# A change to a kernel

A Trainium2 kernel in raw Bass for eight cores. Each change is traced through the code before it is run; then its result is given, and at the end why.

## The inputs

From the reference program:

~~~python
D_MODEL = 1024
BATCH = 1
SEQ = 1024
DEPTH = 2
GRID_W = 64
CTX_LEN = 256
CONV_WIDTH = 512
CONV_K = 3
N_HEADS = 8
N_KV_HEADS = 2
GROUP = N_HEADS // N_KV_HEADS
HEAD_DIM = 64
ATTN_WIDTH = N_HEADS * HEAD_DIM
KV_WIDTH = N_KV_HEADS * HEAD_DIM
WINDOW = 128
BLOCK = 128
ROPE_THETA = 10000.0
ROPE_FREQS = HEAD_DIM // 4
EPS = 1e-6
NEG = -1e30
IN_COLS = 4 * CONV_WIDTH + 2 * ATTN_WIDTH + 2 * KV_WIDTH + 2 * D_MODEL
kernel_name = "hybrid_conv_swa_dit_block"
_drawn_inputs = setup_inputs
def setup_inputs(seed: int = 0) -> dict:
    key = jax.random.key(seed)
    ks = jax.random.split(key, 14)
    nrm = jax.random.normal
    f32 = jnp.float32
    return {
        "x": nrm(ks[0], (BATCH, SEQ, D_MODEL), f32),
        "c": nrm(ks[1], (BATCH, D_MODEL), f32),
        "ctx": nrm(ks[2], (BATCH, CTX_LEN, D_MODEL), f32),
        "c_ctx": nrm(ks[3], (D_MODEL,), f32),
        "norm_w": 1.0 + 0.02 * nrm(ks[4], (DEPTH, D_MODEL), f32),
        "w_mod": nrm(ks[5], (DEPTH, D_MODEL, 3 * D_MODEL), f32) * (0.5 * D_MODEL ** -0.5),
        "b_mod": 0.01 * nrm(ks[6], (DEPTH, 3 * D_MODEL), f32),
        "w_in": nrm(ks[7], (DEPTH, D_MODEL, IN_COLS), f32) * D_MODEL ** -0.5,
        "conv_w": nrm(ks[8], (DEPTH, CONV_K, CONV_WIDTH), f32) * CONV_K ** -0.5,
        "w_a_out": nrm(ks[9], (DEPTH, CONV_WIDTH, D_MODEL), f32) * CONV_WIDTH ** -0.5,
        "w_b_out": nrm(ks[10], (DEPTH, ATTN_WIDTH, D_MODEL), f32) * ATTN_WIDTH ** -0.5,
        "attn_sink": 0.5 * nrm(ks[11], (DEPTH, N_HEADS), f32),
        "w_o": nrm(ks[12], (DEPTH, D_MODEL, D_MODEL), f32) * D_MODEL ** -0.5,
        "final_norm_w": 1.0 + 0.02 * nrm(ks[13], (D_MODEL,), f32),
    }
def setup_inputs(seed=0):
    import zlib
    import numpy as np
    out = dict(_drawn_inputs(seed))
    spreads = {}
    factors = {'ctx': 5.613, 'norm_w': 7.302, 'b_mod': 6.476, 'attn_sink': 8.0, 'final_norm_w': 2.742}
    for name, (base, spread) in spreads.items():
        noise = np.random.default_rng([zlib.crc32(name.encode()), seed]).standard_normal(out[name].shape)
        drawn = base * np.exp(spread * noise) if base else spread * noise
        out[name] = __import__('jax').numpy.asarray(drawn.astype(out[name].dtype))
    for name, factor in factors.items():
        out[name] = (out[name] * factor).astype(out[name].dtype)
    return out
~~~

## The kernel

This version passes the check below. Parts that the changes do not touch are left out, as marked.

~~~python
import concourse.bass as bass
import numpy as np
from concourse import mybir
from contextlib import ExitStack
F32 = mybir.dt.float32
F32R = mybir.dt.float32r
BF16 = mybir.dt.bfloat16
ACT = mybir.ActivationFunctionType
ALU = mybir.AluOpType
AX = mybir.AxisListType
CORES = 8
D, SEQ, CTX, DEPTH, GRID_W = 1024, 1024, 256, 2, 64
CONV, CONV_K, HEADS, KV_HEADS, HD = 512, 3, 8, 2, 64
ATT, BLK, EPS, NEG = HEADS * HD, 128, 1e-6, -1e30
SCALE = HD ** -0.5
P = 128
KT = D // P
CT = CONV // P
PAIRS = HEADS // 2
BANK = 512
# ... lines 21 to 27 left out
WIN = 5 * BLK
LAT = 3 * BLK
MAIN = LAT + 2
OUTER = WIN - MAIN
HALF = OUTER // 2
STORE = MAIN + CTX
MIX = LAT + CTX
KEYS = WIN + CTX
# ... lines 36 to 40 left out
V_CW = V_BM + DEPTH * 3 * KT
V_FN = V_CW + DEPTH * CONV_K * CT
# ... lines 43 to 45 left out
GATES, LATE = KT // 2, 3 * KT
V_ALL = V_SEL + 4 * GATES
RAW = 4
WS = 3
# ... lines 50 to 58 stand in the diff
LAST_LATE = 2
FREE_MID = 3
M_ORDER = [(d, n) for d in range(KT - 2) for n in range(2)] + [(d, n) for n in range(2) for d in (KT - 2, KT - 1)]
class Part:
# ... lines 63 to 68 stand in the diff
        self.kind, self.layer, self.i, self.split = kind, layer, i, split
        self.parts = []
# ... lines 71 to 80 left out
        self.n, self.tiles, self.group = n, tiles, group
# ... lines 82 to 90 left out
    def early(self):
        return self.n < KT
# ... lines 93 to 96 left out
        self.n, self.layer, self.pair, self.block = n, layer, pair, block
        lat = block < CTX_BLK
        self.keys = ([block - 1, block, block + 1] if lat else []) + [CTX_BLK, CTX_BLK + 1]
# ... lines 100 to 105 left out
        self.part = Part(2 * BLK)
class Plan:
# ... lines 108 to 112 left out
    def new_tile(self, kind, layer, i, split=False):
# ... lines 114 to 116 left out
    def pair(self, layer, a, b, size=1):
        if not self.groups or len(self.groups[-1].pairs) == self.groups[-1].size:
            self.groups.append(Group(len(self.groups), size))
        tiles = [self.new_tile("mod", layer, a), self.new_tile("mod", layer, b)]
# ... lines 121 to 124 left out
        t = self.new_tile(kind, layer, i, layer == 0 or kind in "vk")
        lead = False
        if kind in "vk":
# ... lines 128 to 131 left out
        elif kind in ("wa", "wb"):
# ... lines 133 to 136 left out
        elif kind in ("C", "U"):
# ... lines 138 to 140 left out
        t.parts = [Part(*span) for span in spans]
# ... lines 142 to 149 left out
    def build(self):
        it = self.items
        due = []
        for layer in range(DEPTH):
# ... lines 154 to 192 left out
            def queries(pair):
                slots = self.tile("q", layer, pair)
                return slots, [("stack", slots[0][1], n) for n in range(len(slots))]
            if layer == 0:
                k, v = self.tile("k", 0, 0), self.tile("v", 0, 0)
# ... lines 198 to 219 stand in the diff
                it += [("stack", keys, 2), ("vturn", 0)] + stacks
                fill(3)
# ... lines 222 to 270 left out
                    self.late.append(self.new_tile("mod", 1, j))
# ... lines 272 to 291 left out
    def place_late(self):
        it = self.items
        first = it.index(("silu",)) + 1
# ... lines 295 to 304 left out
        for j, (t, s) in enumerate(passes):
            t.passes.append(j)
# ... lines 307 to 312 stand in the diff
        self.raw_before = {}
        for n, item in enumerate(self.items):
# ... lines 315 to 327 left out
            if item[0] == "slot":
                item[1].ends = n
                if item[1].begins is None:
# ... lines 331 to 336 stand in the diff
                    part.s, part.bank, part.off, with_.frees = with_.s, with_.bank, with_.w, False
                elif item[0] == "slot" and (item[1].layer, item[1].kind, item[1].i) == (0, "q", 0):
                    part.s, part.bank, slots = slots, BANKS + item[2], slots + 1
                else:
                    part.s, part.bank, part.turn = slots, ring % BANKS, ring // BANKS
# ... lines 342 to 348 stand in the diff
                if t.kind == "wo":
                    part.square, squares = squares, squares + 1
# ... lines 351 to 353 left out
                if t.kind in ("Z", "zb"):
# ... lines 355 to 361 stand in the diff
                part = self.find("wo", 0, KT - 1).parts[item[2]]
# ... lines 363 to 366 left out
        self.split = [t for t in self.tiles if t.split]
# ... lines 368 to 370 left out
        at = {}
# ... lines 372 to 383 stand in the diff
                after, low = placed[t.u]
# ... lines 385 to 399 left out
        early = {t.raw for group in self.groups if group.early() for t in group.tiles()}
# ... lines 401 to 431 left out
    def last(self, kind, layer, i=None, n=-1):
        return [t for t in self.tiles if t.kind == kind and t.layer == layer
                and i in (None, t.i)][-1].parts[n]
    def find(self, kind, layer, i):
        return next(t for t in self.tiles if (t.kind, t.layer, t.i) == (kind, layer, i))
def norm_parts(layer):
    if layer == 0:
        return [("x", 0, MAIN, 0), ("x", MAIN, CTX, MAIN), ("o", 0, OUTER, STORE)]
    return [("x", 1, LAT, 1), ("x", MAIN, CTX, MAIN)]
# ... lines 441 to 446 left out
def build(nc, plan, xa_in, vec_in, sil_in, cos_in, sin_in, mask_in, wt, out):
    stack = ExitStack()
    with stack:
        def sb(name, shape, dt=F32):
            return stack.enter_context(nc.sbuf_tensor(name, shape, dt))
# ... lines 452 to 459 left out
        ident, ident_b, ones = sb("ident", [P, P]), sb("ident_b", [P, P], BF16), sb("ones", [P, P])
        mask = sb("mask", [P, 6, BLK], BF16)
        cos_s, sin_s = sb("cos_s", [P, WIN]), sb("sin_s", [P, WIN])
        eps = sb("eps", [P, 1])
        vec = sb("vec", [P, V_ALL])
        silu_t, silu_p = sb("silu_t", [P, 2 * KT]), sb("silu_p", [P, KT, SHIFTS + ROWS])
# ... lines 466 to 471 stand in the diff
            sb(n, [P, 2, 2]) for n in ("mx", "negm", "sinkin", "sinkexp", "rsum", "rden"))
# ... lines 473 to 479 stand in the diff
        mid, kS, v_all, silu_b = (z6[n] for n in ("mid", "kS", "v_all", "silu_b"))
        z5 = zone([("early", [P, EARLY, KT * P], F32)], [("fourth", [P, 2, KT * P], F32R)],
                  [("szb", [P, PAIRS, MIX], F32)])
        early, fourth, szb = z5["early"], z5["fourth"], z5["szb"]
# ... lines 484 to 504 left out
        yS, xa, yf, h_own, x_own = (z1[n] for n in ("yS", "xa", "yf", "h_own", "x_own"))
        vraw, k_raw, k_shuf, k_out, m = (z1[n] for n in ("vraw", "k_raw", "k_shuf", "k_out", "m"))
        hO, mask_f, prob, pt, q_st, tanh_b, x1 = (
            z3[n] for n in ("hO", "mask_f", "prob", "pt", "q_st", "tanh_b", "x1"))
        acc, sq, hf = (z4[n] for n in ("acc", "sq", "hf"))
        cbs, cus, cvs, ths = ([z4[n], z1[n + "1"]] for n in ("cb", "cu", "cv", "th"))
        pp = stack.enter_context(nc.psum_tensor("pp", [P, BANKS, BANK], F32))
        pS = stack.enter_context(nc.psum_tensor("pS", [P, 3 * BANK], F32))
        pM = stack.enter_context(nc.psum_tensor("pM", [P, BANK], F32))
        def sem(name):
            return stack.enter_context(nc.semaphore(name))
        def sems(name, n):
            return [sem(f"{name}{i}") for i in range(n)]
        const_ready, vec_got, tab_got, silu_tanh, silu_ready, mask_ready, nsink_ready, half_bias = (
            sem(n) for n in ("const_ready", "vec_got", "tab_got", "silu_tanh", "silu_ready",
                             "mask_ready", "nsink_ready", "half_bias"))
        silu_got, late_tanh, late_silu, late_sum = (
            sem(n) for n in ("silu_got", "late_tanh", "late_silu", "late_sum"))
        x_got = sems("x_got", XCHUNKS)
# ... lines 524 to 526 left out
        slot_read = sems("slot_read", BANKS + 2)
        row_done, rows_kept, mod_done, modv_ready, moda_ready, modg_ready, own_t, own_ready = (
            sem(n) for n in ("row_done", "rows_kept", "mod_done", "modv_ready", "moda_ready", "modg_ready",
                             "own_t", "own_ready"))
        sq_ready, sqv_ready, sq_used, sq_added, sum_done, rms_ready, rstd_ready, spread_done, acc_ready = (
            sem(n) for n in ("sq_ready", "sqv_ready", "sq_used", "sq_added", "sum_done", "rms_ready", "rstd_ready",
# ... lines 533 to 538 stand in the diff
        v_turned, v_hi, v_lo = sem("v_turned"), sem("v_hi"), sem("v_lo")
        scores_done, mx_ready, negm_ready, sinkin_ready, exp_done, den_ready, rden_ready, p_ready = (
            sem(n) for n in ("scores_done", "mx_ready", "negm_ready", "sinkin_ready", "exp_done",
# ... lines 542 to 544 left out
        tanh_done, pads_zero, conv_step, y_hi, y_lo = (
            sem(n) for n in ("tanh_done", "pads_zero", "conv_step", "y_hi", "y_lo"))
# ... lines 547 to 550 left out
        def wait(eng, s, value):
            if value > 0:
                eng.wait_ge(s, value)
        def wait_summed(eng, part):
            eng.wait_ge(mm_done, part.s + 1)
        def wait_read(eng, part):
# ... lines 557 to 564 stand in the diff
            else:
                eng.wait_ge(kv_ready, part.kv + 1)
# ... lines 567 to 585 left out
            return 2 * i
# ... lines 587 to 607 stand in the diff
        def raw_tile(t):
# ... lines 609 to 649 left out
        def rope_places(t, part):
            if t.kind == "k":
                at = part.pos - CTX if part.src == "o" else part.pos
                places = [(k_raw, part.pos), (k_shuf, at), (k_out, at)]
            else:
                places = [(tensor, part.pos) for tensor in (q_raw, q_shuf, q_out)]
            if part.rope is None:
                places = places[:1]
            return [tensor[:, at:at + part.w] for tensor, at in places]
# ... lines 659 to 670 left out
        def key_cols(t, part):
            if part.src == "o":
                return [(0, 0, HALF), (HALF, HALF + MAIN, HALF)]
            if part.col == MAIN:
                return [(0, WIN, CTX)]
            return [(0, HALF + part.col, part.w)]
# ... lines 677 to 685 left out
        def _(sp):
            def load(t):
# ... lines 688 to 690 left out
                elif t.slot >= RAW + MORE + EARLY and plan.after_attention(t, before):
                    wait_summed(sp, x_av[0])
                    if t.slot >= RAW + MORE + EARLY + FREE_MID:
                        sp.wait_ge(late_sum, plan.passes)
                elif before:
# ... lines 696 to 706 stand in the diff
                    sp.dma_start(mask_f[:], mask_in).then_inc(tab_got, 16)
            for h in range(2):
                sp.wait_ge(out_ready, h + 1)
# ... lines 710 to 713 left out
        def _(pool):
            for t, value in ((silu_p, 0.0), (ident, 0.0), (ident_b, 0.0), (ones, 1.0), (eps, EPS)):
                pool.memset(t[:], value).then_inc(const_ready, 1)
            pool.wait_ge(const_ready, 3)
            for mat in (ident, ident_b):
# ... lines 719 to 724 stand in the diff
                for t in plan.split_after.get(n, []):
                    if t.ws_before() is not None:
                        wait_used(act, plan.split[t.ws_before()])
                    wait_raw(act, t)
                    act.activation(halves(t, 0), raw_tile(t), ACT.Copy).then_inc(w_hi, 1)
            def wait_roped(t, part):
# ... lines 731 to 737 stand in the diff
                    act.wait_ge(scores_done, steps_before(1, 0))
# ... lines 739 to 747 left out
            def stack_q(t, part):
                wait_roped(t, part)
# ... lines 750 to 756 stand in the diff
                act.activation(q_st[HD:P, 1, cols], r[HD:P], ACT.Copy).then_inc(st_hi, 1)
# ... lines 758 to 768 left out
            for at, item in enumerate(plan.items):
                kind = item[0]
                if kind == "silu":
                    act.wait_ge(silu_got, 16)
                    act.activation(tanh_b[:], silu_b[:], ACT.Tanh, scale=0.5).then_inc(late_tanh, 1)
                    act.wait_ge(late_silu, 1)
# ... lines 775 to 781 stand in the diff
                    wait(act, sq_used, k - 2)
                    act.activation(to, xa[:, k, :], ACT.Square).then_inc(sq_ready, 1)
                elif kind == "stat":
                    layer, n = item[1:]
# ... lines 786 to 798 stand in the diff
                elif kind == "own":
                    for k in range(KT):
                        act.wait_ge(own_t, k + 1)
                        act.activation(h_own[:, k, :], h_own[:, k, :], ACT.Identity,
                                       bias=modv[:, 1, k, 0:1]).then_inc(own_ready, 1)
# ... lines 804 to 809 left out
                elif kind == "modk":
# ... lines 811 to 813 left out
                    act.activation(modv[:, 0, k, :], pM[:, 4 * k:4 * k + 2], ACT.Identity,
# ... lines 815 to 829 stand in the diff
                    wait_summed(act, plan.find("wo", 0, KT - 1).parts[part])
                    if (part, k0) == (1, 0):
                        wait_read(act, plan.find("wo", 0, KT - 1).parts[0])
                        act.activation(x_own[:], x1[:, :, OWN:OWN + BLK], ACT.Copy).then_inc(x_kept, 1)
                    _, col, w, _ = norm_parts(layer)[part]
# ... lines 835 to 839 left out
                elif kind == "shift":
                    act.wait_ge(modv_ready, list(plan.mods_before).index(("modv", 1, 0, 3 * KT)) + 1)
                    wait_summed(act, plan.find("wo", 0, KT - 1).parts[0])
                    for s, col in enumerate((0, MAIN - 1)):
                        last = act.activation(hS[:, 0, :, col], modv[:, 1, 0:KT, s], ACT.Copy)
                    last.then_inc(shift_hi, 1)
# ... lines 846 to 852 stand in the diff
                        act.activation(to, to, ACT.Identity, bias=kv_bias[:, part.kv:part.kv + 1])\
# ... lines 854 to 974 left out
        def _(dve):
# ... lines 976 to 982 stand in the diff
                dve.tensor_tensor(shuf, shuf, sin_s[:, rope_cols(t, part)], ALU.mult).then_inc(rope_sin, 1)
                dve.wait_ge(rope_cos, part.rope + 1)
                dve.wait_ge(rope_sin, part.rope + 1)
                dve.tensor_tensor(after, after, shuf, ALU.add).then_inc(rope_out, 1)
# ... lines 987 to 1008 left out
            def low(t):
                dve.wait_ge(w_hi, t.u + 1)
                dve.tensor_tensor(halves(t, 1), raw_tile(t), halves(t, 0).bitcast(F32), ALU.subtract)\
                    .then_inc(w_lo[t.ws()], 1)
# ... lines 1013 to 1015 left out
            def scaled(layer, part, k, to):
                name, col, w, a = norm_parts(layer)[part]
                s = 1 if col == MAIN else 0
                dve.scalar_tensor_tensor(out=to[:, 0:w],
                                         in0=x1[:, k, col:col + w] if layer else xa[:, k, a:a + w],
                                         scalar=mod_a[:, layer, k, s:s + 1], in1=acc[:, a:a + w],
                                         op0=ALU.mult, op1=ALU.mult).then_inc(xn_ready, 1)
# ... lines 1023 to 1030 left out
            def lowered(layer, part, k, h):
                name, col, w, _ = norm_parts(layer)[part]
                s = 1 if col == MAIN else 0
                to = hS if name == "x" else hO
                dve.wait_ge(hh_ready, norm_before(layer, part, k) + 1)
                dve.scalar_tensor_tensor(out=to[:, 1, k, col:col + w], in0=h[:, 0:w],
                                         scalar=modv[:, layer, k, s:s + 1],
                                         in1=to[:, 0, k, col:col + w].bitcast(F32),
                                         op0=ALU.add, op1=ALU.subtract).then_inc(hl_ready, 1)
# ... lines 1040 to 1083 left out
            for at, item in enumerate(plan.items):
# ... lines 1085 to 1101 left out
                elif kind == "square" and item[1] == KT - 1:
                    k = item[1]
                    dve.wait_ge(x_got[k // XK], 16)
# ... lines 1105 to 1134 stand in the diff
                    group = list(plan.mods_before).index(item) + 1
                    if layer:
# ... lines 1137 to 1193 left out
                elif kind == "rope":
                    rope(item[1], item[1].parts[item[2]])
                elif kind == "slot":
# ... lines 1197 to 1203 stand in the diff
                        dve.tensor_tensor(kv_place(t, part), src(part), acc[:, part.col:part.col + part.w], ALU.mult)\
                            .then_inc(kv_scaled, 1)
# ... lines 1206 to 1356 left out
        def _(pe):
            def open_part(part):
# ... lines 1359 to 1365 stand in the diff
                elif t.kind == "q" and layer and t.i == 0:
# ... lines 1367 to 1423 left out
            for item in plan.items:
                kind = item[0]
                if kind == "row":
                    pair, group = item[1], item[1].group
# ... lines 1428 to 1433 stand in the diff
                        for k in range(KT):
                            g = k % GROUPS
# ... lines 1436 to 1441 left out
                elif kind == "modsum":
                    group = item[1]
                    tiles = group.tiles()
                    pe.wait_ge(rows_kept, group.n + 1)
                    wait(pe, modv_ready, group.sum_after)
                    at = 4 * group.n if group.early() else 2 * (tiles[0].layer * 3 * KT + tiles[0].i)
                    pe.matmul(pM[:, at:at + 2 * len(tiles)], rows_s[:], vec[:, V_SEL:V_SEL + 2 * len(tiles)],
# ... lines 1449 to 1491 stand in the diff
                    wait_added(pe, 0, KT - 1, n)
# ... lines 1493 to 1497 left out
                        project(*item[1:])
# ... lines 1499 to 1505 stand in the diff
                        for n, b in enumerate(blocks[4 * r:4 * r + 4]):
                            at = r * BANK + n * BLK
# ... lines 1508 to 1562 left out
    tokens = np.concatenate([np.arange(HALF, HALF + MAIN), np.arange(HALF), np.arange(HALF + MAIN, WIN)])
# ... lines 1564 to 1592 left out
    plan = Plan()
# ... lines 1594 to 1600 left out
        kind, layer, i = t.kind, t.layer, t.i
        if kind in ("wa", "wb"):
# ... lines 1603 to 1616 left out
    for core in range(CORES):
        win = padded[core * BLK:core * BLK + WIN]
        tokens = np.concatenate([win[HALF:HALF + MAIN], ctx[0], win[:HALF], win[HALF + MAIN:]])
# ... lines 1620 to 1630 left out
~~~

## The check

Each version is built for the chip and then run in the instruction-level simulator with its race detector on. The run must end, and the outputs must be finite and agree with the reference within bounds. A version can fail by a data race, a semaphore race, a deadlock, NaN or inf, wrong values, a read of memory that it has not written, or a refusal by the build. The simulator fills memory that was never written with NaN and refuses most reads of bytes that still belong to an earlier tile.

## Change 1, to the kernel above

~~~diff
--- before.py
+++ after.py
@@ -50,9 +50,13 @@
 MORE = 2 * WS
 BANKS = 4
 EARLY = 2
-XCHUNKS = 4
+XCHUNKS = KT
 XK = KT // XCHUNKS
 GROUPS, ROWS = 4, 32
+SQ_POOL = (1, 3, 5)
+X_AFTER = {("k", 0): (0,), ("mod", 1): (1, 2), ("mod", 2): (3,), ("mod", 3): (4, 5), ("mod", 4): (6, 7)}
+FIRSTS = 8
+SPREAD_K = 6
 SHIFTS = 4 * GATES - 2
 CHUNK = KEYS // GROUPS
 MID = 5
@@ -63,6 +67,7 @@
     def __init__(self, w, src=None, col=None, pos=None):
         self.w, self.src, self.col, self.pos = w, src, col, pos
         self.rope = self.stack = self.kv = None
+        self.pre, self.first = 0, None
         self.off, self.frees, self.turn, self.lead, self.n = 0, True, 0, 0, w
 class Tile:
     def __init__(self, kind, layer, i, split):
@@ -198,22 +203,27 @@
                 slots, stacks = queries(0)
                 keys = k[0][1]
                 early = [self.pair(0, j, KT + j) for j in range(KT)]
-                def rows_at(j):
-                    return [("row", early[j])] if j < KT else []
+                def rows(j):
+                    return [("row", early[j])]
                 def summed(j):
-                    return [("modsum", early[j].group), ("modk", j), ("norm0", j)] if j < KT else []
-                def first(kind, j):
-                    return [("first", kind, j)]
-                it += [("square", j) for j in range(KT)]
-                it += [("stat", 0, 0), ("rstd", 0, 0), ("table",)] + rows_at(0) + [("spread",)] + summed(0)
-                it += first("k", 0) + rows_at(1) + summed(1) + rows_at(2) + first("k", 1) + summed(2)
-                it += first("v", 0) + first("v", 1) + rows_at(3) + first("k", 2) + summed(3) + first("v", 2)
-                it += first("q", 0) + rows_at(4) + first("q", 1) + summed(4) + first("k", 3) + first("q", 2)
-                it += first("v", 3) + rows_at(5) + first("q", 3)
-                for j in range(4, KT):
-                    it += summed(j + 1) + first("k", j)
-                    it += first("v", j) + rows_at(j + 2) + first("q", j) if j < KT - 1 else first("q", j) + first("v", j)
-                it += k + slots + v + [("stack", keys, 0)]
+                    return [("modsum", early[j].group), ("modk", j), ("pre", j)]
+                def first(kinds, j):
+                    return [("first", kind, j) for kind in kinds]
+                def square(*js):
+                    return [("square", j) for j in js]
+                def norms(*js):
+                    return [("norm0", j) for j in js]
+                it += rows(0) + summed(0) + square(0) + first("kv", 0)
+                it += rows(1) + summed(1) + square(1) + first("kv", 1) + square(2) + first("q", 0) + first("q", 1)
+                it += rows(2) + summed(2) + first("kv", 2) + square(3) + first("q", 2)
+                it += rows(3) + summed(3) + first("k", 3) + square(4) + first("v", 3) + square(5) + first("q", 3)
+                it += rows(4) + summed(4) + first("k", 4) + square(6) + first("v", 4) + square(7) + first("q", 4)
+                it += [("stat", 0, 0), ("rstd", 0, 0), ("table",)] + rows(5) + summed(5) + first("k", 5)
+                it += [("spread", 0)] + first("v", 5) + [("spread", 1)] + first("q", 5) + rows(6) + summed(6) + norms(0)
+                it += first("k", 6) + rows(7) + first("v", 6) + summed(7) + norms(1, 2) + first("q", 6)
+                it += first("k", 7) + norms(3, 4) + first("qv", 7) + norms(5, 6)
+                it += norms(7) + k + slots + v + [("pads",)]
+                it += [("frope", t, n) for t, n in ((keys, 0), (keys, 2), (slots[0][1], 0))] + [("stack", keys, 0)]
                 fill(1)
                 it.append(("stack", keys, 1))
                 fill(1)
@@ -307,6 +317,7 @@
         self.passes = len(passes)
     def number(self):
         squares = adds = kvs = 0
+        firsts = 0
         slots = ring = ropes = stacks = splits = tanhs = 0
         self.mods_before = {}
         self.th_tiles = []
@@ -331,6 +342,9 @@
                     item[1].begins = n
             if item[0] in ("slot", "av"):
                 part = item[1].part if item[0] == "av" else item[1].parts[item[2]]
+                if item[0] == "slot" and item[1].layer == 0 and (item[1].kind in "vk" or (item[1].kind, item[1].i) == ("q", 0)):
+                    part.first, firsts = firsts, firsts + 1
+                    part.pre = (3 if item[1].kind == "q" else 2) if item[2] == 0 else 0
                 shared = item[0] == "slot" and item[1].layer == 0 and item[1].kind in "vk"
                 if shared and item[2] == 2:
                     with_ = item[1].parts[1]
@@ -342,7 +356,7 @@
                     slots, ring = slots + 1, ring + 1
             if item[0] == "slot":
                 t, part = item[1], item[1].parts[item[2]]
-                if t.kind in "kq" and (part.src == "o" or part.col != MAIN) and part.lead == 0:
+                if t.kind in "kq" and (part.src == "o" or part.col != MAIN) and part.lead == 0 and part.first is None:
                     part.rope, ropes = ropes, ropes + 1
                 if t.layer and t.kind in "vk":
                     part.kv, kvs = kvs, kvs + 1
@@ -355,7 +369,7 @@
                     part.tanh, tanhs = tanhs, tanhs + 1
                     if item[2] == 0:
                         self.th_tiles.append(t)
-            if item[0] == "rope":
+            if item[0] in ("rope", "frope"):
                 part = item[1].parts[item[2]]
                 part.rope, ropes = ropes, ropes + 1
             if item[0] == "added" and item[1] == 0:
@@ -372,12 +386,12 @@
         for n, item in enumerate(self.items):
             if item[0] == "modsum":
                 at["modsum", item[1].n] = n
-            elif item[0] in ("modk", "norm0"):
+            elif item[0] in ("modk", "pre"):
                 at[item] = n
             elif item[0] == "stack" and item[1].layer == 0 and item[1].i == 0:
                 at["stack", item[1].kind, item[2]] = n
-        placed = [(at["modk", 0], None), (at["norm0", 1], at["norm0", 1]), (at["norm0", 2], at["norm0", 2]),
-                  (at["norm0", 6], at["norm0", 6]), (at["stack", "k", 0], at["stack", "k", 0]),
+        placed = [(at["modk", 0], None), (at["pre", 0], at["pre", 0]), (at["pre", 1], at["pre", 1]),
+                  (at["pre", 6], at["pre", 6]), (at["stack", "k", 0], at["stack", "k", 0]),
                   (at["stack", "k", 2], at["stack", "k", 2]), (at["stack", "q", 1], at["stack", "q", 1])]
         for t in self.split:
             if t.u < len(placed):
@@ -466,6 +480,7 @@
         rows_s = sb("rows_s", [P, P])
         late_s = sb("late_s", [P, LATE, 2])
         kv_bias = sb("kv_bias", [P, 4])
+        f_bias, f_last = sb("f_bias", [P, 6]), sb("f_last", [P, FIRSTS])
         modv, mod_a = sb("modv", [P, DEPTH, 3 * KT, 2]), sb("mod_a", [P, DEPTH, KT, 2])
         nsink, nw_b = sb("nsink", [P, DEPTH * HEADS]), sb("nw_b", [P, 2, KT])
         mx, negm, sinkin, sinkexp, rsum, rden = (
@@ -473,7 +488,7 @@
         raw = sb("raw", [P, RAW, KT * P])
         z0 = zone([("more", [P, MORE, KT * P], F32)], [("ws", [P, WS, 2, KT * P], F32R)])
         more, ws = z0["more"], z0["ws"]
-        hS = sb("hS", [P, 2, KT, STORE], F32R)
+        hS = sb("hS", [P, 2, KT, STORE + 2], F32R)
         z6 = zone([("mid", [P, MID, KT * P], F32)],
                   [("mid_", [P, FREE_MID, KT * P], F32), ("silu_b", [P, 2 * D], F32)],
                   [("kS", [P, 2, KV_HEADS, KEYS], F32R), ("v_all", [P, KEYS // BLK, KV_HEADS, P], F32R)])
@@ -533,6 +548,8 @@
                              "spread_done", "acc_ready"))
         rest_ready, shift_hi, shift_lo, kv_scaled, kv_ready = (
             sem(n) for n in ("rest_ready", "shift_hi", "shift_lo", "kv_scaled", "kv_ready"))
+        s0_hi, s0_lo, ph_ready, pl_ready, blk_done, f_scaled, f_ready, sqp_ready = (
+            sem(n) for n in ("s0_hi", "s0_lo", "ph_ready", "pl_ready", "blk_done", "f_scaled", "f_ready", "sqp_ready"))
         xn_ready, hh_ready, hl_ready = (sem(n) for n in ("xn_ready", "hh_ready", "hl_ready"))
         rope_cos, rope_shuf, rope_sin, rope_out, st_hi, st_lo = (
             sem(n) for n in ("rope_cos", "rope_shuf", "rope_sin", "rope_out", "st_hi", "st_lo"))
@@ -557,8 +574,33 @@
             eng.wait_ge(slot_read[part.bank], part.turn + 1)
         def src(part):
             if part.bank >= BANKS:
-                return pS[:, (part.bank - BANKS) * BANK:(part.bank - BANKS) * BANK + part.w]
-            return pp[:, part.bank, part.off + part.lead:part.off + part.lead + part.w]
+                at = (part.bank - BANKS) * BANK + part.pre
+                return pS[:, at:at + part.w]
+            at = part.off + part.lead + part.pre
+            return pp[:, part.bank, at:at + part.w]
+        def first_bank(part):
+            bank = pS[:, (part.bank - BANKS) * BANK:(part.bank - BANKS + 1) * BANK] if part.bank >= BANKS \
+                else pp[:, part.bank, :]
+            if part.src == "o":
+                return bank[:, part.off:part.off + OUTER], hO, slice(0, OUTER)
+            if part.col == MAIN:
+                return bank[:, 0:CTX], hS, slice(MAIN + 2, MAIN + 2 + CTX)
+            return bank[:, 0:MAIN + 2], hS, slice(0, MAIN + 2)
+        def first_places(t, part):
+            if t.kind == "v":
+                return [(vraw[:, b:b + w], a, w) for a, b, w in key_cols(t, part)]
+            return [(rope_places(t, part)[0], 0, part.w)]
+        def first_bias(t, part):
+            at = 2 * "kqv".index(t.kind) + (1 if part.col == MAIN else 0)
+            return f_bias[:, at:at + 1]
+        def wait_taken(eng, part):
+            if part.first is None:
+                wait_kv(eng, part)
+            else:
+                eng.wait_ge(f_ready, part.first + 1)
+        def pre_parts(k):
+            return [(hS, slice(2, 2 + MAIN), slice(0, MAIN), 0), (hS, slice(2 + MAIN, 2 + STORE), slice(MAIN, STORE), 1),
+                    (hO, slice(0, OUTER), slice(STORE, KEYS), 0)]
         def wait_kv(eng, part):
             if part.kv is None:
                 wait_read(eng, part)
@@ -587,21 +629,23 @@
         YB = 2 * CT
         def m_before(layer, d, n):
             return M_ORDER.index((d, n)) if layer == 0 else 2 * KT + d
-        SQUARES = KT - 1
+        SQUARES = KT - 1 - len(SQ_POOL)
         def sq_before(layer, j, n):
             return SQUARES + plan.find("wo", layer, j).parts[n].square
         def wait_added(eng, layer, j, n):
             eng.wait_ge(sq_added, plan.find("wo", layer, j).parts[n].added + 1)
         def norm_before(layer, part, k):
-            return 3 * k + part if layer == 0 else 3 * KT + part * KT + k
+            return 2 * k + part if layer == 0 else 2 * KT + part * KT + k
         def h_of(part):
             return hO if part.src == "o" else hS
         def squares(k):
             return acc[:] if k % 3 == 2 else sq[:, k % 3]
         def grouped():
             return sq[:, 1, CHUNK:2 * CHUNK]
+        def spread_to(g):
+            return pM[:, 2 * P:2 * P + CHUNK] if g % 2 else pS[:, 2 * BANK:2 * BANK + CHUNK]
         def rows_of(group):
-            return pS[:, 2 * BANK:2 * BANK + P] if group.early() else pM[:, P:2 * P]
+            return pM[:, P:2 * P]
         STATS = {0: 1, 1: 2, 2: 1}
         def stat_before(layer):
             return sum(STATS[n] for n in range(layer))
@@ -696,11 +740,11 @@
                     wait_raw_free(sp, before)
                 sp.dma_start(raw_tile(t), wt[t.raw]).then_inc(raw_got[t.slot], 16)
             sp.dma_start(vec[:], vec_in).then_inc(vec_got, 16)
-            for n in range(XCHUNKS):
-                k = slice(n * XK, (n + 1) * XK)
-                sp.dma_start(xa[:, k], xa_in[:, k]).then_inc(x_got[n], 16)
             for t in plan.tiles:
                 load(t)
+                if t.layer == 0 and (t.kind == "k" or t.kind == "mod" and KT <= t.i < 2 * KT):
+                    for k in X_AFTER.get((t.kind, t.i % KT), ()):
+                        sp.dma_start(xa[:, k], xa_in[:, k]).then_inc(x_got[k], 16)
                 if t.raw == plan.tables_after:
                     sp.dma_start(cos_s[:], cos_in).then_inc(tab_got, 16)
                     sp.dma_start(sin_s[:], sin_in).then_inc(tab_got, 16)
@@ -719,6 +763,10 @@
                 pool.affine_select(out=mat[:], in_=mat[:], compare_op=ALU.not_equal, fill=1.0,
                                    base=0, pattern=[[-1, P]], channel_multiplier=1)\
                     .then_inc(const_ready, 1)
+            for k in SQ_POOL:
+                pool.wait_ge(x_got[k], 16)
+                wait(pool, sq_used, k - 2)
+                pool.tensor_tensor(squares(k), xa[:, k, :], xa[:, k, :], ALU.mult).then_inc(sqp_ready, 1)
         @block.scalar
         def _(act):
             def split_after(n):
@@ -731,7 +779,7 @@
                 if part.rope is not None:
                     act.wait_ge(rope_out, part.rope + 1)
                 else:
-                    wait_kv(act, part)
+                    wait_taken(act, part)
             def stack_k(t, part):
                 wait_roped(t, part)
                 if t.layer:
@@ -750,7 +798,7 @@
                 wait(act, scores_done, steps_before(t.layer, 0 if t.layer else t.i))
                 if t.layer:
                     act.wait_ge(x_kept, 1)
-                    act.wait_ge(hl_ready, 5 * KT)
+                    act.wait_ge(hl_ready, 4 * KT)
                 cols = mix(part)
                 r = roped(t, part)
                 act.activation(q_st[0:HD, 0, cols], r[0:HD], ACT.Copy)
@@ -775,7 +823,7 @@
                     act.dma_start(x1[:], xa_in[:, :, 0:STORE]).then_inc(x1_got, 16)
                 elif kind == "square":
                     k = item[1]
-                    if k == KT - 1:
+                    if k == KT - 1 or k in SQ_POOL:
                         continue
                     act.wait_ge(x_got[k // XK], 16)
                     to = squares(k)
@@ -786,13 +834,13 @@
                     a, w = stat_parts(1)[n] if layer else (0, CHUNK)
                     act.wait_ge(const_ready, 7)
                     act.wait_ge(sum_done, stat_before(layer) + n + 1)
-                    act.activation(acc[:, a:a + w] if layer else grouped(), pS[:, n * BANK:n * BANK + w], ACT.Sqrt,
+                    bank = n if layer else 2
+                    act.activation(acc[:, a:a + w] if layer else grouped(), pS[:, bank * BANK:bank * BANK + w], ACT.Sqrt,
                                    bias=eps[:, 0:1], scale=1.0 / D).then_inc(rms_ready, 1)
                 elif kind == "spread":
-                    for h in range(2):
-                        act.wait_ge(spread_done, h + 1)
-                        act.activation(acc[:, 2 * h * CHUNK:2 * (h + 1) * CHUNK].rearrange("p (g t) -> p g t", g=2),
-                                       pp[:, 2 * h:2 * h + 2, 0:CHUNK], ACT.Copy, scale=1.0 / ROWS)\
+                    for g in (2 * item[1], 2 * item[1] + 1):
+                        act.wait_ge(spread_done, g + 1)
+                        act.activation(acc[:, g * CHUNK:(g + 1) * CHUNK], spread_to(g), ACT.Copy, scale=1.0 / ROWS)\
                             .then_inc(acc_ready, 1)
                 elif kind == "table":
                     act.preload_act_table(ACT.Exp)
@@ -815,15 +863,25 @@
                                    bias=vec[:, V_BM + k:V_BM + k + 1], scale=0.5)
                     act.activation(mod_a[:, 0, k, :], pM[:, 4 * k + 2:4 * k + 4], ACT.Identity,
                                    bias=nw_b[:, 1, k:k + 1], scale=nw_b[:, 0, k:k + 1]).then_inc(modv_ready, 1)
+                elif kind == "pre":
+                    k = item[1]
+                    act.wait_ge(modv_ready, k + 1)
+                    act.wait_ge(x_got[k], 16)
+                    act.activation(hS[:, 0, k, 0:2], modv[:, 0, k, :], ACT.Copy).then_inc(s0_hi, 1)
+                    for to, cols, tokens, s in pre_parts(k):
+                        act.activation(to[:, 0, k, cols], xa[:, k, tokens], ACT.Copy, scale=mod_a[:, 0, k, s:s + 1])\
+                            .then_inc(ph_ready, 1)
                 elif kind == "norm0":
                     k = item[1]
-                    act.wait_ge(modv_ready, k + 1)
-                    for part in range(3):
-                        name, col, w, _ = norm_parts(0)[part]
-                        s = 1 if col == MAIN else 0
+                    if k < KT - 1:
+                        act.wait_ge(blk_done, k + 1)
+                    else:
+                        wait_summed(act, plan.find("v", 0, 0).parts[-1])
+                    for part in range(2):
+                        _, col, w, _ = norm_parts(0)[part]
                         act.wait_ge(xn_ready, norm_before(0, part, k) + 1)
-                        act.activation((hS if name == "x" else hO)[:, 0, k, col:col + w], hf[:, part, 0:w],
-                                       ACT.Identity, bias=modv[:, 0, k, s:s + 1]).then_inc(hh_ready, 1)
+                        act.activation(hS[:, 0, k, col:col + w], hf[:, (2 * k + part) % 4, 0:w], ACT.Identity,
+                                       bias=modv[:, 0, k, part:part + 1]).then_inc(hh_ready, 1)
                 elif kind == "norm":
                     layer, part, k0, k1 = item[1:]
                     act.wait_ge(moda_ready, 1)
@@ -846,7 +904,12 @@
                 elif kind == "slot":
                     t, n = item[1:]
                     part, layer = t.parts[n], t.layer
-                    if part.kv is not None:
+                    if part.first is not None:
+                        act.wait_ge(f_scaled, part.first + 1)
+                        for to, _, _ in first_places(t, part):
+                            last = act.activation(to, to, ACT.Identity, bias=first_bias(t, part))
+                        last.then_inc(f_ready, 1)
+                    elif part.kv is not None:
                         act.wait_ge(kv_scaled, part.kv + 1)
                         wait_read(act, part)
                         to = kv_place(t, part)
@@ -976,7 +1039,7 @@
             def rope(t, part):
                 before, shuf, after = rope_places(t, part)
                 dve.wait_ge(tab_got, 48)
-                wait_kv(dve, part)
+                wait_taken(dve, part)
                 dve.tensor_tensor(after, before, cos_s[:, rope_cols(t, part)], ALU.mult).then_inc(rope_cos, 1)
                 dve.stream_shuffle(shuf, before, list(range(16, 32)) + list(range(16))).then_inc(rope_shuf, 1)
                 dve.wait_ge(rope_shuf, part.rope + 1)
@@ -1105,30 +1168,38 @@
                     to = squares(k)
                     dve.wait_ge(sq_used, k - 2)
                     dve.tensor_tensor(to, xa[:, k, :], xa[:, k, :], ALU.mult).then_inc(sqv_ready, 1)
+                elif kind == "pre":
+                    k = item[1]
+                    if k == 0:
+                        low(plan.split[0])
+                    dve.wait_ge(s0_hi, k + 1)
+                    dve.tensor_tensor(hS[:, 1, k, 0:2], modv[:, 0, k, :], hS[:, 0, k, 0:2].bitcast(F32), ALU.subtract)\
+                        .then_inc(s0_lo, 1)
+                    for n, (to, cols, tokens, s) in enumerate(pre_parts(k)):
+                        dve.wait_ge(ph_ready, 3 * k + n + 1)
+                        dve.scalar_tensor_tensor(out=to[:, 1, k, cols], in0=xa[:, k, tokens],
+                                                 scalar=mod_a[:, 0, k, s:s + 1], in1=to[:, 0, k, cols].bitcast(F32),
+                                                 op0=ALU.mult, op1=ALU.subtract).then_inc(pl_ready, 1)
                 elif kind == "norm0":
                     k = item[1]
-                    dve.wait_ge(modv_ready, k + 1)
+                    dve.wait_ge(acc_ready, GROUPS)
                     for part in range(2):
-                        dve.wait_ge(acc_ready, part + 1)
-                        if k:
-                            dve.wait_ge(hl_ready, norm_before(0, part, k - 1) + 1)
-                        scaled(0, part, k, hf[:, part])
-                        if k == part == 0:
-                            low(plan.split[0])
-                    lowered(0, 0, k, hf[:, 0])
-                    if k:
-                        dve.wait_ge(hl_ready, norm_before(0, 2, k - 1) + 1)
-                    scaled(0, 2, k, hf[:, 2])
-                    for part in (1, 2):
-                        lowered(0, part, k, hf[:, part])
-                    if k == KT - 1:
-                        dve.wait_ge(hl_ready, 3 * KT)
-                        dve.memset(cus[0][:, MAIN:MAIN + 1], 0.0)
-                        dve.memset(ths[0][:, LAT:MAIN], 0.0)
-                        dve.memset(cus[0][:, STORE + 1:STORE + 2], 0.0).then_inc(pads_zero, 1)
-                        dve.wait_ge(pads_zero, 1)
-                        dve.wait_ge(tab_got, 48)
-                        dve.tensor_copy(mask[:], mask_f[:]).then_inc(mask_ready, 1)
+                        if k > 1:
+                            dve.wait_ge(hl_ready, norm_before(0, part, k - 2) + 1)
+                        scaled(0, part, k, hf[:, (2 * k + part) % 4])
+                    for part in range(2):
+                        lowered(0, part, k, hf[:, (2 * k + part) % 4])
+                elif kind == "pads":
+                    dve.wait_ge(hl_ready, 2 * KT)
+                    dve.wait_ge(f_scaled, FIRSTS)
+                    dve.memset(cus[0][:, MAIN:MAIN + 1], 0.0)
+                    dve.memset(ths[0][:, LAT:MAIN], 0.0)
+                    dve.memset(cus[0][:, STORE + 1:STORE + 2], 0.0).then_inc(pads_zero, 1)
+                    dve.wait_ge(pads_zero, 1)
+                    dve.wait_ge(tab_got, 48)
+                    dve.tensor_copy(mask[:], mask_f[:]).then_inc(mask_ready, 1)
+                elif kind == "frope":
+                    rope(item[1], item[1].parts[item[2]])
                 elif kind == "modv":
                     layer, t0, t1 = item[1:]
                     first = layer * 3 * KT + t0
@@ -1197,7 +1268,18 @@
                     t, n = item[1:]
                     part, layer = t.parts[n], t.layer
                     cb, cu, cv, th = (bufs[layer] for bufs in (cbs, cus, cvs, ths))
-                    if part.kv is not None:
+                    if part.first is not None:
+                        wait_summed(dve, part)
+                        if n == 0:
+                            at = 2 * "kqv".index(t.kind)
+                            dve.tensor_copy(f_bias[:, at:at + 2], first_bank(part)[0][:, 0:2])
+                        base = STORE if part.src == "o" else part.col
+                        for to, a, w in first_places(t, part):
+                            last = dve.tensor_tensor(to, src(part)[:, a:a + w], acc[:, base + a:base + a + w], ALU.mult)
+                        last.then_inc(f_scaled, 1)
+                        if part.frees:
+                            dve.tensor_copy(f_last[:, part.first:part.first + 1], first_bank(part)[0][:, 0:1]).then_inc(slot_read[part.bank], 1)
+                    elif part.kv is not None:
                         wait_summed(dve, part)
                         dve.wait_ge(rstd_ready, stat_before(1) + 1 + n)
                         dve.wait_ge(rest_ready, 1)
@@ -1359,7 +1441,9 @@
                 wait(pe, slot_read[part.bank], part.turn)
             def wait_tokens(t, n, k):
                 layer = t.layer
-                if t.kind == "v":
+                if layer == 0 and (t.kind, t.i) == ("C", 0):
+                    pe.wait_ge(hl_ready, norm_before(0, n, k) + 1)
+                elif t.kind == "v":
                     pe.wait_ge(hl_ready, norm_before(layer, n, k) + 1)
                     if layer:
                         pe.wait_ge(shift_lo, 1)
@@ -1428,6 +1512,8 @@
                     wait(pe, rows_kept, group.n)
                     if not group.early():
                         wait(pe, modv_ready, pair.rows_after)
+                    if group.n == SPREAD_K:
+                        pe.wait_ge(acc_ready, GROUPS)
                     for e, t in enumerate(pair.tiles):
                         wait_raw(pe, t)
                         at = SHIFTS - 2 * (pair.place + e)
@@ -1449,43 +1535,51 @@
                               start=True, stop=True).then_inc(mod_done, 1)
                     if group.n == 0:
                         for n in range(3):
-                            pe.matmul(pS[:, BANK:BANK + LAT], ones[:], xa[:, n, 0:LAT], start=True, stop=True)
+                            pe.matmul(pS[:, BANK:BANK + P], ones[:], ones[:], start=True, stop=True)
                 elif kind == "square":
                     k = item[1]
                     if k == KT - 1:
                         pe.wait_ge(sqv_ready, 1)
+                    elif k in SQ_POOL:
+                        pe.wait_ge(sqp_ready, SQ_POOL.index(k) + 1)
                     else:
-                        pe.wait_ge(sq_ready, k + 1)
+                        pe.wait_ge(sq_ready, k + 1 - sum(1 for other in SQ_POOL if other < k))
+                    if k == 0:
+                        pe.wait_ge(const_ready, 7)
                     for g in range(GROUPS):
-                        last = pe.matmul(pS[g * ROWS:(g + 1) * ROWS, 0:CHUNK], ones[:, 0:ROWS],
-                                         squares(k)[:, g * CHUNK:(g + 1) * CHUNK], start=(k == 0), stop=(k == KT - 1))
+                        last = pe.matmul(pS[g * ROWS:(g + 1) * ROWS, 2 * BANK:2 * BANK + CHUNK], ones[:, 0:ROWS],
+                                         squares(k)[:, g * CHUNK:(g + 1) * CHUNK], start=(k == 0), stop=(k == KT - 1),
+                                         skip_group_check=True)
                     last.then_inc(sum_done if k == KT - 1 else sq_used, 1)
                 elif kind == "spread":
                     pe.wait_ge(rstd_ready, 1)
-                    for g in range(GROUPS):
+                    for g in (2 * item[1], 2 * item[1] + 1):
                         rows = slice(g * ROWS, (g + 1) * ROWS)
-                        last = pe.matmul(pp[:, g, 0:CHUNK], ones[rows, :], grouped()[rows, :], start=True, stop=True)
-                        if g % 2:
-                            last.then_inc(spread_done, 1)
+                        if item[1]:
+                            pe.wait_ge(acc_ready, g - 1)
+                        pe.matmul(spread_to(g), ones[rows, :], grouped()[rows, :], start=True, stop=True)\
+                            .then_inc(spread_done, 1)
                 elif kind == "first":
                     kind, k = item[1:]
                     t = plan.find(kind, 0, 0)
                     if k == 0:
-                        pe.wait_ge(acc_ready, 2)
                         pe.wait_ge(w_hi, t.u + 1)
                     for n, part in enumerate(t.parts):
-                        pe.wait_ge(hh_ready, norm_before(0, n, k) + 1)
-                        o = src(part)
-                        a, c = h_of(part), slice(part.col, part.col + part.w)
+                        pe.wait_ge(ph_ready, 3 * k + n + 1)
+                        o, a, c = first_bank(part)
                         hi, lo = (halves(t, x)[:, k * P:(k + 1) * P] for x in range(2))
                         pe.matmul(o, hi, a[:, 0, k, c], start=(k == 0 and n < 2), stop=False, skip_group_check=True)
                         if k == n == 0:
                             wait_split(pe, t)
                         pe.matmul(o, lo, a[:, 0, k, c], start=False, stop=False, skip_group_check=True)
-                        pe.wait_ge(hl_ready, norm_before(0, n, k) + 1)
+                        pe.wait_ge(pl_ready, 3 * k + n + 1)
+                        if n == 0:
+                            pe.wait_ge(s0_lo, k + 1)
                         last = pe.matmul(o, hi, a[:, 1, k, c], start=False, stop=(k == KT - 1), skip_group_check=True)
                         if k == KT - 1 and part.frees:
                             last.then_inc(mm_done, 1)
+                    if kind == "q" and k < KT - 1:
+                        last.then_inc(blk_done, 1)
                 elif kind == "stat" and item[1]:
                     layer, n = item[1:]
                     a, w = stat_parts(layer)[n]
@@ -1499,7 +1593,7 @@
                 elif kind == "vturn":
                     layer = item[1]
                     for part in plan.find("v", layer, 0).parts + plan.find("q", layer, 0).parts:
-                        wait_kv(pe, part)
+                        wait_taken(pe, part)
                     pe.wait_ge(rms_ready, stat_before(layer + 1))
                     blocks = v_blocks(layer)
                     for r in range(V_ROUNDS[layer]):
~~~

### Trace

1. Hunks in order.
- Constants: `XCHUNKS = KT` makes 8 x chunks; new `SQ_POOL`, `X_AFTER`, `FIRSTS`, `SPREAD_K`.
- `Part` gains `pre` and `first`.
- The item list now interleaves rows, sums, "pre", squares and firsts, and puts the norms after the spreads.
- `number` assigns `first`, `pre` and the "frope" rope indices.
- `placed` moves the splits to "pre" items.
- New `f_bias`, `f_last`; `hS` is two columns wider; eight new semaphores.
- New helpers; `SQUARES`, `norm_before`, `spread_to` and `rows_of` change.
- SP sends x between weight loads; Pool takes three squares.
- ACT, DVE and PE bodies change for square, stat, spread, pre, norm0, slot, first, pads and frope.

2. Bank shapes. `KEYS` = 896, `CHUNK` = 224, `MAIN` = 386, `STORE` = 642, `OUTER` = 254. The lat part covers `bank[:, 0:MAIN + 2]`, 388 of 512 columns. The q part has pre 3 and width 384, ending at 387. The ctx part takes 0:256 and the outer part 256:510 of the same bank. `start=(k == 0 and n < 2)` leaves part 2 to find cleared bits and overwrite, which the Trainium skill's PSUM page gives as a working idiom for disjoint columns. Closed.

3. Does `mm_done` match `part.s`? Slots are numbered k, q, v: k has 0 and 1, q has 2 and 3, v has 4 and 5. At k = 7 the PE runs `first("k", 7)`, then `first("qv", 7)`, so increments come as k, k, q, q, v, v. Parts with `frees` False do not increment. It matches. `FIRSTS` is 3 + 2 + 3 = 8, the number of `f_scaled` increments.

4. Squares. ACT takes 0, 2, 4, 6; Pool 1, 3, 5; DVE 7. The PE wait `k + 1 - sum(...)` gives 1, 2, 3, 4 for the ACT ones and 1, 2, 3 for Pool. Buffer k % 3 is rewritten after `sq_used` reaches k - 2, when square k - 3 is consumed. `SQUARES` = 7 - 3 = 4 matches the `sq_ready` count. Hidden uses of `sq_before` against `sq_used`, which still counts 7, are not visible.

5. Does bank pS 2 hold two users at once? Squares accumulate there until `sum_done`. ACT's Sqrt reads it, and spread g = 0 writes after `rstd_ready`. Spread g = 2 waits `acc_ready` 1, and g = 3 waits 2. Each `spread_to` bank has been read before it is rewritten. Closed.

6. Bank pM now takes early rows at 128:256, modsums at 4k, and odd spreads at 256:480. Can row j + 1 write while ACT's modk j reads the bank? On the PE a first for block j always stands between: kv 0 before rows 1, k 5 before rows 6, k 6 before rows 7. That first waits `ph_ready` 3j + 1, raised by ACT's "pre" j after modk j. Spreads come after first k 5, and rows 6 wait `acc_ready` 4. Closed.

7. The in-place change of `hS`. Norm0 k overwrites what the firsts read. ACT waits `blk_done` k + 1, raised by q's last matmul of block k, and in each block k and v precede q. MATMULs complete in program order by the skill's TensorE page. Norm0 7 waits for v's last part. DVE's low half waits `hh_ready`, which follows that. Closed.

8. Deadlock? ACT norm0 1 and 2 need `blk_done` 3, given before rows 3. Norms 5 and 6 need block 6's q, which the PE issues before `first("k", 7)`. The firsts need only `ph_ready`, `pl_ready` and `s0_lo`, all from pre. Spread 0 on ACT follows pre 5, which needs rows 5 alone. No cycle in the printed lines.

9. `hf[:, (2 * k + part) % 4]` reaches index 3, where the old norm0 used 0 to 2. The declaration of `hf` is in lines left out and is not changed; whether it has four planes cannot be settled. Its reuse waits for `hl_ready` of k - 2, so the rotation itself is ordered.

10. Counts. Layer 0 now raises `hl_ready` 16 times, so 3 * KT becomes 2 * KT and 5 * KT becomes 4 * KT. `stack_q` uses `4 * KT`; `norm_before` for layer 1 starts at 16. Consistent.

11. Evacuation. DVE writes `f_bias` from bank columns 0:2, then raises `f_scaled`. ACT adds `first_bias` after that wait and raises `f_ready`. Columns 0 and 1 of `hS` hold the two shifts, written by `s0_hi` and `s0_lo`, and the firsts wait on both through `ph_ready` and `s0_lo`. The `acc` bases are 0 or 1, `MAIN`, and `STORE`; 642 + 254 = 896. `pads` waits `FIRSTS` before it reuses that zone. Rope indices follow frope order k0, k2, q0, the order DVE runs them. Closed.

12. `ones` in the warm-up `pS[:, BANK:BANK + P], ones[:], ones[:]` comes before square 0's `const_ready` wait. The old first item, a square, also read `ones` on the PE with no printed wait, so an ordering in lines left out must have covered it there. Whether it still covers the new order is not printed.

13. The splits. `ws` overlays `more`: 6 raw slots, two per `ws` entry. Formerly u = 1 split at norm0 1, after row pair 1 was used. Now v splits at pre 0, before row pair 1. For u < 3 the printed code has a wait only `if t.ws_before() is not None`. If two slots under v's entry hold pair 1, ACT would overwrite weights the PE has yet to read, a race. By pre 0 the consumed raws are mod 0, mod 8 and k: three tiles against four overlaid slots. Against this, slot assignment follows `after, low = placed[t.u]` and `early = {...}` in lines left out, and could use the new positions to keep such slots clear. `fourth` over `early` also gives a further entry whose mapping by `ws()` is hidden. The printed lines leave this open.

14. x loads: chunk 0 follows k, the rest follow the second mod tiles 1 to 4. By creation order these are about the first 13 tiles. Pool's `tensor_tensor` has SBUF operands only. Space grows by about 200 bytes per partition.

15. `wait_tokens` now waits `hl_ready` only for C 0 in layer 0 among the non-v cases shown. That suffices if C 0 is the first tile projected; the fill order is not printed.

16. Forecast. Every printed count, bank handover and wait closes. The riskiest new access that closes is norm0's in-place write to `hS`, ordered by `act.wait_ge(blk_done, k + 1)`. The main open risk is the earlier v split over `more`, a race if the slot assignment does not follow the new placement; next is the plane count of `hf`. A pass is the likelier result.

Verdict before the run: it passes the check (chance of passing: 64 in 100).

### Result

The version passed the check.

## Why change 1 passed

A near version failed with a data race:

~~~text
RaceCondition: Single-core race (core 0)
WRITE(f_last) without proper synchronization with prior op WRITE(f_last) which is DVE instruction #73, but this WRITE is only synchronized with DVE instructions through #68.
Prior Instruction I-1864 : DVE TensorCopy out=[dt.float32@f_last_set:[[1, 128], [1, 1]]] in=[dt.float32@pp_set:[[2048, 128], [1, 1]]]  update:S[slot_read0]++1
Current Instruction I-1869 : DVE TensorCopy out=[dt.float32@f_last_set:[[1, 128], [1, 1]]] in=[dt.float32@pp_set+768:[[2048, 128], [1, 1]]]  update:S[slot_read1]++1
~~~

From that version to this one:

~~~diff
--- before.py
+++ after.py
@@ -222,6 +222,6 @@
                 it += [("spread", 0)] + first("v", 5) + [("spread", 1)] + first("q", 5) + rows(6) + summed(6) + norms(0)
                 it += first("k", 6) + rows(7) + first("v", 6) + summed(7) + norms(1, 2) + first("q", 6)
-                it += first("k", 7) + norms(3, 4) + first("vq", 7) + norms(5, 6)
-                it += k + norms(7) + slots + v + [("pads",)]
+                it += first("k", 7) + norms(3, 4) + first("qv", 7) + norms(5, 6)
+                it += norms(7) + k + slots + v + [("pads",)]
                 it += [("frope", t, n) for t, n in ((keys, 0), (keys, 2), (slots[0][1], 0))] + [("stack", keys, 0)]
                 fill(1)
@@ -481,5 +481,5 @@
         late_s = sb("late_s", [P, LATE, 2])
         kv_bias = sb("kv_bias", [P, 4])
-        f_bias, f_last = sb("f_bias", [P, 6]), sb("f_last", [P, 1])
+        f_bias, f_last = sb("f_bias", [P, 6]), sb("f_last", [P, FIRSTS])
         modv, mod_a = sb("modv", [P, DEPTH, 3 * KT, 2]), sb("mod_a", [P, DEPTH, KT, 2])
         nsink, nw_b = sb("nsink", [P, DEPTH * HEADS]), sb("nw_b", [P, 2, KT])
@@ -877,5 +877,5 @@
                         act.wait_ge(blk_done, k + 1)
                     else:
-                        wait_summed(act, plan.find("q", 0, 0).parts[-1])
+                        wait_summed(act, plan.find("v", 0, 0).parts[-1])
                     for part in range(2):
                         _, col, w, _ = norm_parts(0)[part]
@@ -1279,5 +1279,5 @@
                         last.then_inc(f_scaled, 1)
                         if part.frees:
-                            dve.tensor_copy(f_last[:], first_bank(part)[0][:, 0:1]).then_inc(slot_read[part.bank], 1)
+                            dve.tensor_copy(f_last[:, part.first:part.first + 1], first_bank(part)[0][:, 0:1]).then_inc(slot_read[part.bank], 1)
                     elif part.kv is not None:
                         wait_summed(dve, part)
~~~

The easiest place to break is the throwaway copy that frees a bank. After the multiplies of each part with `part.frees`, DVE runs `dve.tensor_copy(f_last[:, part.first:part.first + 1], first_bank(part)[0][:, 0:1]).then_inc(slot_read[part.bank], 1)`. No printed line between two such copies makes DVE wait for the earlier one. The version stays right because each copy has its own column. `part.first, firsts = firsts, firsts + 1` numbers the parts 0 to 7, and `sb("f_last", [P, FIRSTS])` has 8 columns. The copies use columns 0 and 2 (k), 3 and 4 (q), 5 and 7 (v).

The near version had `sb("f_last", [P, 1])` and copied into `f_last[:]`. Its message names two DVE copies: I-1864, with `slot_read0`, from `pp_set`, and I-1869, with `slot_read1`, from `pp_set+768`. With 512 columns per bank, 768 is bank 1 at offset 256, so these are the k tile's lat and outer parts. The earlier write is DVE instruction #73, and the later one is synchronized only through #68.

The deciding rule comes from the message: two unsynchronized DVE writes of the same bytes are a race even though one engine makes both. No printed line reads `f_last`, so the failure appears to matter only to the checker; a chip is not run. The near version's changed item order and norm wait are not what the message names.

The trace in hindsight. The forecast was right, but no step tested the `f_last` writes; step 11 closes the evacuation without them.

Step 1 lists `spread_to` among the helpers that change; the diff adds it as a new one.

Step 7, "in each block k and v precede q": false for block 7, where `first("qv", 7)` puts q before v; its separate wait for v is correct.

Step 8, "Norms 5 and 6 need block 6's q": norm 5 waits `blk_done` 6, block 5's q; only norm 6 waits 7. "norm0 1 and 2 need `blk_done` 3": norm 1 needs 2. "needs rows 5 alone": pre 5 also waits `x_got[5]`. "The firsts need only `ph_ready`, `pl_ready` and `s0_lo`, all from pre": at block 0 they also wait for the weight split, through `pe.wait_ge(w_hi, t.u + 1)` and `wait_split(pe, t)`.

Step 16, "Every printed count, bank handover and wait closes": too broad, since the `f_last` writes were not tested; steps 9, 12, 13 and 15 stayed open only over left-out lines.

Those open doubts (`hf` planes, `ones`, the v split, C 0) rested on left-out lines; the pass settles them for the simulator only.

To carry over. When a change adds a dummy copy whose only purpose is to raise a semaphore, check its destination as well: repeated copies into the same bytes with no wait that covers the earlier one and no explicit drain between them are reported as a race even on one engine, while separate columns avoid it.
